# A change to a kernel

A Trainium2 kernel in raw Bass. Each change is traced through the code before it is run; then its result is given, and at the end why.

## The inputs

From the reference program:

~~~python
D_MODEL = 1024
BATCH = 1
SEQ = 256
DEPTH = 1
N_MEM = 256
D_MIX = D_MODEL
D_MLSTM = D_MIX // 2
N_MLSTM_HEADS = 4
MLSTM_HEAD_DIM = D_MLSTM // N_MLSTM_HEADS
MLSTM_CHUNK = 128
CONV_WIDTH = 5
D_GMLP = D_MIX - D_MLSTM
N_GMLP_GROUPS = 4
GMLP_GROUP_DIM = D_GMLP // N_GMLP_GROUPS
GMLP_CHUNK = 128
N_GATES = 4 * N_MLSTM_HEADS
PROJ_COLS = 4 * D_MLSTM + N_GATES + 2 * D_GMLP
N_XATTN_HEADS = 4
XATTN_HEAD_DIM = D_MODEL // N_XATTN_HEADS
N_EXPERT_GROUPS = 4
EXPERTS_PER_GROUP = 8
N_EXPERTS = N_EXPERT_GROUPS * EXPERTS_PER_GROUP
TOP_K_IN_GROUP = 2
D_EXPERT = D_MODEL // 2
MOE_BLOCK = 128
RMS_EPS = 1e-6
LN_EPS = 1e-5
NEG_INIT = -1e30
DEPTH_2 = 2
N_BRANCHES = 3
NORM_EPS = 1e-6
D_HYENA = 512
HYENA_EMB_DIM = 33
HYENA_FILTER_ORDER = 64
HYENA_FAST_DECAY_PCT = 0.3
HYENA_SLOW_DECAY_PCT = 1.5
HYENA_DECAY_TARGET = 1e-2
GLA_HEADS = 4
GLA_KEY_DIM = 512
GLA_VALUE_DIM = 512
GLA_HEAD_K = GLA_KEY_DIM // GLA_HEADS
GLA_HEAD_V = GLA_VALUE_DIM // GLA_HEADS
GLA_CHUNK = 64
def setup_inputs(seed=0):
    out = dict(first_inputs(seed))
    for name, value in second_inputs(seed + 1).items():
        if name != "x":
            out[name + "_2"] = value
    return out
def setup_inputs(seed=0):
    import zlib
    import numpy as np
    out = dict(_drawn_inputs(seed))
    spreads = {}
    factors = {'conv_b': 4.993, 'b_rg': 8.0, 'ln_v_b': 5.698}
    for name, (base, spread) in spreads.items():
        noise = np.random.default_rng([zlib.crc32(name.encode()), seed]).standard_normal(out[name].shape)
        drawn = base * np.exp(spread * noise) if base else spread * noise
        out[name] = jnp.asarray(drawn.astype(out[name].dtype))
    for name, factor in factors.items():
        out[name] = (out[name] * factor).astype(out[name].dtype)
    return out
~~~

## The kernel

This version passes the check below. Parts that the changes do not touch are left out, as marked.

~~~python
import concourse.bass as bass
from concourse import mybir
import contextlib
import numpy as np
F32 = mybir.dt.float32
F32R = mybir.dt.float32r
BF16 = mybir.dt.bfloat16
I32 = mybir.dt.int32
ALU = mybir.AluOpType
ACT = mybir.ActivationFunctionType
AX = mybir.AxisListType
T = 256
# ... lines 13 to 39 left out
N_PAR = _n
# ... lines 41 to 107 left out
class Signal:
    def __init__(self, nc, name, step=1):
        self.sem, self.step, self.n, self.at, self.known = nc.alloc_semaphore(name), step, 0, {}, False
    def up(self, *event):
        self.n += self.step
        if event:
            assert self.at.setdefault(event, self.n) == self.n, (self.sem.name, event)
        return self.sem, self.step
    def __getitem__(self, event):
        event = event if isinstance(event, tuple) else (event,)
# ... lines 118 to 124 left out
    def wait_ge(self, sem, value):
        if self.met.get(sem.name, 0) < value:
            self.met[sem.name] = value
            if self.engine:
                self.engine.wait_ge(sem, value)
    def then_inc(self, sem, step):
        return self
    def matmul(self, *a, **k):
        return self.engine.matmul(*a, **k) if self.engine else self
    def transpose(self, *a):
        return self.engine.transpose(*a) if self.engine else self
    def activation(self, *a, **k):
        return self.engine.activation(*a, **k) if self.engine else self
# ... lines 138 to 147 left out
    def tensor_reduce(self, *a):
        return self.engine.tensor_reduce(*a) if self.engine else self
# ... lines 150 to 196 left out
def homes():
# ... lines 198 to 206 left out
    assert u == U_B2 + R
# ... lines 208 to 210 left out
class Region:
    def __init__(self, nc, start, end):
        self.nc, self.o, self.end = nc, start, end
    def __call__(self, name, shape, dt=F32, keep=True):
# ... lines 215 to 218 left out
        if keep:
            self.o += (n + 31) // 32 * 32
        assert self.o <= self.end, (name, self.o, self.end)
        return t
class Memory:
    def __init__(self, nc):
        def at(name, shape, off, dt=F32):
            return nc.alloc_sbuf_tensor_at(name, shape, dt, offset=off)
        fix = Region(nc, BASE, 229344)
        self.X = fix("X", [128, 2, 1024])
        HA_AT = fix.o
        self.HA = fix("HA", [128, 8, 256], F32R)
        LA_AT = fix.o
        self.LA = fix("LA", [128, 8, 256], F32R)
        HB_AT = fix.o
        self.HB = fix("HB", [128, 8, 256], F32R)
        LB_AT = fix.o
        self.LB = fix("LB", [128, 8, 256], F32R)
        WH_AT = fix.o
        self.WH = fix("WH", [128, NH, 1024], F32R)
        self.PARS = fix("PARS", [128, N_PAR])
        self.CONS = fix("CONS", [128, N_CON])
        self.SM = fix("SM", [128, 240])
        self.CNT = fix("CNT", [128, 8], I32)
        self.JNK = fix("JNK", [128, 2, 512], BF16)
        self.DIAG = fix("DIAG", [128, 2, 128])
        self.RING = fix("RING", [128, R, 2048], keep=False)
        self.RINGL = fix("RINGL", [128, R, 2048], F32R)
        Z, ZEND = fix.o, fix.end
        self.P = [nc.alloc_psum_tensor(f"P{i}", [128, 512], F32) for i in range(8)]
# ... lines 249 to 282 left out
        assert WR_AT + 8192 <= K1_AT - 8192
# ... lines 284 to 295 left out
        assert z.o <= WF_AT
# ... lines 297 to 302 left out
        assert z.o == WR_AT
# ... lines 304 to 330 left out
        assert WF_AT + 4096 + 16384 <= K1_AT - 8192
        self.GF = at("GF", [128, 2, 512], GS_AT)
        self.HTF = at("HTF", [128, 4, 256], GS_AT + 4096)
        self.K0W = at("K0W", [128, 2, 2, 512], HA_AT)
        self.K0 = at("K0", [128, 2, 2, 512], HB_AT)
        z = Region(nc, LA_AT, LA_AT + 8192)
# ... lines 337 to 344 left out
        self.QPC = b2("QPC", [128, 2, 260])
        self.CVT = b2("CVT", [128, 2, 256])
        QT_AT = b2.o
# ... lines 348 to 382 left out
        assert SM_AT + 8192 <= K1_AT
        self.HH = at("HH", [128, 4, 256], OO_AT, F32R)
        self.HL = at("HL", [128, 4, 256], QT_AT, F32R)
        self.GB = at("GB", [128, 1024], LAB_AT)
        self.YB = at("YB", [128, 2, 1024], Z)
        self.FH = at("FH", [128, 4, 256], HB_AT, F32R)
        self.FL = at("FL", [128, 4, 256], HB_AT + 4096, F32R)
        self.GEL = at("GEL", [128, 2, 256], QT_AT)
        self.BN = at("BN", [128, 2, 512], SM_AT)
        self.BT = at("BT", [128, 4, 256], SM_AT + 4096)
        self.RAW = {}
# ... lines 394 to 399 stand in the diff
                          ("ez", K1_AT - 8192), ("ext", Z + 8192), ("eha", HA_AT), ("ela", LA_AT), ("ew0", WH_AT),
                          ("ew1", WH_AT + 8192), ("ew2", WH_AT + 16384)):
            self.slot[name] = at(name, [128, 2048], off)[:, :]
        self.free = {b: [] for b in range(8)}
        self.bank = {}
        self.held = set()
        self.turn, self.misc = 0, 0
    def con(self, name, a=0, b=None, p=128):
        c = CON[name]
        return self.CONS[0:p, c + a:c + (CON_WIDTH.get(name, 128) if b is None else b)]
    def par(self, name, i=0, p=128, p0=0):
        return self.PARS[p0:p0 + p, PAR[name] + i:PAR[name] + i + 1]
    def raw(self, c):
        return self.slot[self.home[c // 2]][:, (c % 2) * 1024:(c % 2) * 1024 + 1024]
    def lo(self, c):
        return self.RINGL[:, self.home[c // 2], (c % 2) * 1024:(c % 2) * 1024 + 1024]
    def hi(self, c):
        return self.WH[:, (c + 1) % NH if c < B2 else (c - B2) % NH, :]
    def next_bank(self, event, hold=False):
        while self.turn % 4 in self.held:
            self.turn += 1
        b = self.turn % 4
        self.turn += 1
        if hold:
            self.held.add(b)
        self.bank[event] = b
        return b
# ... lines 427 to 431 left out
        self.free = {b: [] for b in range(8)}
# ... lines 433 to 438 left out
class Operand:
    def __init__(self, hi, lo, hi_mark, lo_mark):
        self.hi, self.lo, self.hi_mark, self.lo_mark = hi, lo, hi_mark, lo_mark
class Signals:
    def __init__(self, nc):
# ... lines 444 to 447 left out
        self.stream = signal("stream")
# ... lines 449 to 455 left out
        self.hi = signal("hi")
# ... lines 457 to 460 left out
        self.evac = signal("evac")
        self.func = signal("func")
        self.gen_a = signal("gen_a")
        self.lo = signal("lo")
# ... lines 465 to 471 left out
        self.drain = signal("drain")
        self.vec = signal("vec")
        self.conv = signal("conv")
# ... lines 475 to 479 left out
        self.cleared_p = signal("cleared_p")
# ... lines 481 to 492 left out
    def lo_of(self, c):
        return self.lo_p if c in LOW_ON_POOL else self.lo
    def counted(self):
        for sig in self.every:
# ... lines 497 to 510 left out
def lo_half(e, m, s, c):
    e.wait_ge(*s.hi[c])
    e.tensor_tensor(m.lo(c), m.raw(c), plain(m.hi(c)), ALU.subtract).then_inc(*s.lo_of(c).up(c))
# ... lines 514 to 517 left out
def square(e, m, s, x, column, scale, *event, width=512):
    n = s.square.n
    e.wait_ge(s.square.sem, n - 1)
    e.activation(m.JNK[:, n % 2 if n > 1 else 0, 0:width], x, ACT.Square, bias=0.0, scale=scale,
                 accum_out=column).then_inc(*s.square.up(*event))
def mean_square(e, m, s, tag, t, n):
    square(e, m, s, m.X[:, t, n * 512:(n + 1) * 512], m.SM[:, 200 + 2 * t + n:201 + 2 * t + n], (1.0 / D) ** 0.5, tag, t, n)
# ... lines 525 to 552 left out
def rstd_diagonal(e, m, s, tag, t, before=None):
# ... lines 554 to 569 left out
        m.free[b] = [(s.norm_lo, (tag, t, 4 * i + 3))]
def norm_hi(e, m, s, tag, hi, gain, t, i):
    e.wait_ge(*s.turned[tag, t, i])
    for q in range(4):
        k = 4 * i + q
        e.activation(hi[:, k, t * 128:(t + 1) * 128], m.P[4 + 2 * t + i][:, q * 128:(q + 1) * 128], ACT.Copy,
                     scale=m.par(gain, k)).then_inc(*s.norm_hi.up(tag, t, k))
def norm_lo(e, m, s, tag, hi, lo, gain, t, i):
    ta = slice(t * 128, (t + 1) * 128)
    e.wait_ge(*s.norm_hi[tag, t, 4 * i + 3])
    for q in range(4):
        k = 4 * i + q
        e.scalar_tensor_tensor(lo[:, k, ta], m.P[4 + 2 * t + i][:, q * 128:(q + 1) * 128], m.par(gain, k),
                               plain(hi[:, k, ta]), ALU.mult, ALU.subtract).then_inc(*s.norm_lo.up(tag, t, k))
def normed(s, tag, hi, lo):
    return Operand(hi, lo, lambda k, t: (s.norm_hi, (tag, t, k)), lambda k, t: (s.norm_lo, (tag, t, k)))
def stream_t(e, m, s, c, a, freed, kt=8, parts=1):
    hi, lo = m.hi(c), m.lo(c)
    b = m.next_bank(c)
    e.wait_ge(*s.hi[c])
    for q in range(parts):
        out = m.P[b][:, q * 256:(q + 1) * 256]
        for k in range(kt):
            w = slice((q * kt + k) * 128, (q * kt + k + 1) * 128)
            for t in range(2):
                sig, event = a.hi_mark(k, t)
                e.wait_ge(*sig[event])
            for sig, event in m.free[b]:
                e.wait_ge(*sig[event])
            e.matmul(out, hi[:, w], a.hi[:, k, :], start=k == 0, stop=False)
            e.wait_ge(*s.lo_of(c)[c])
            e.matmul(out, lo[:, w], a.hi[:, k, :], start=False, stop=False)
            for t in range(2):
                sig, event = a.lo_mark(k, t)
                e.wait_ge(*sig[event])
# ... lines 605 to 610 stand in the diff
    for i in range(2):
        k = 2 * pairs[j] + i
        w = slice(i * 512, (i + 1) * 512)
        first, last = j == 0 and i == 0, j == 3 and i == 1
        e.wait_ge(*s.hi[c])
        sig, event = a.hi_mark(k, t)
        e.wait_ge(*sig[event])
        if first:
# ... lines 619 to 621 left out
        e.wait_ge(*s.lo_of(c)[c])
        e.matmul(m.P[b][:, :], a.hi[:, k, ta], lo[:, w], start=False, stop=False)
        sig, event = a.lo_mark(k, t)
        e.wait_ge(*sig[event])
        p = e.matmul(m.P[b][:, :], a.lo[:, k, ta], hi[:, w], start=False, stop=last)
    return p
def stream_rows(e, m, s, chunks, j, a, freed, pairs=(0, 1, 2, 3)):
    if j == 0:
        for t in range(2):
            m.next_bank((chunks[0], t), True)
    c = chunks[j]
    hi, lo = m.hi(c), m.lo(c)
    e.wait_ge(*s.hi[c])
    for i in range(2):
        k = 2 * pairs[j] + i
        w = slice(i * 512, (i + 1) * 512)
        for t in range(2):
            b = m.bank[chunks[0], t]
            ta = slice(t * 128, (t + 1) * 128)
            first, last = j == 0 and i == 0, j == 3 and i == 1
            sig, event = a.hi_mark(k, t)
# ... lines 643 to 647 left out
            e.wait_ge(*s.lo_of(c)[c])
            e.matmul(m.P[b][:, :], a.hi[:, k, ta], lo[:, w], start=False, stop=False)
            sig, event = a.lo_mark(k, t)
            e.wait_ge(*sig[event])
            p = e.matmul(m.P[b][:, :], a.lo[:, k, ta], hi[:, w], start=False, stop=last)
            if last and t == 0:
                p.then_inc(*s.stream.up("t0", c))
                m.held.discard(b)
                m.free[b] = [freed(0)]
    p.then_inc(*s.stream.up(c))
    if j == 3:
        m.held.discard(b)
        m.free[b] = [freed(1)]
def stream_tile(e, m, s, c0, j, t, a, freed, pairs=(0, 1, 2, 3)):
    if j == 0:
        m.next_bank((c0, t))
# ... lines 664 to 669 left out
    if j == 3:
        m.free[b] = [freed]
# ... lines 672 to 674 left out
def order(d, t):
    return slice(t * 128, t * 128 + 128) if d == 0 else slice(t * 128 + 127, (t * 128 - 1) if t else None, -1)
# ... lines 677 to 679 left out
def sync_start(e, m, s, A):
    e.dma_start(m.X[:, 0, :], A["x"][0]).then_inc(*s.x_in.up(0))
    e.dma_start(m.CONS[:, 0:128], A["con"][:, 0:128]).then_inc(*s.ident_in.up(0))
    e.dma_start(m.PARS[:, :], A["par"]).then_inc(*s.par_in.up(0))
    fetch(e, m, s, A, 0)
    e.dma_start(m.X[:, 1, :], A["x"][1]).then_inc(*s.x1_in.up(0))
# ... lines 686 to 700 left out
def gpsimd_start(e, m, s):
    e.memset(m.QP[:, :, :], 0.0).then_inc(*s.cleared_p.up("QP"))
    e.memset(m.V1[:, :, :, 128:130], 1.0).then_inc(*s.cleared_p.up("V1"))
    e.memset(m.ONEROW[:, :], 1.0).then_inc(*s.cleared_p.up("ONEROW"))
# ... lines 705 to 715 left out
def tensor_mixer(e, m, s):
    a = normed(s, "mix", m.HA, m.LA)
    norm_turn(e, m, s, "mix", m.X, 0)
    for j in range(3):
        stream_tile(e, m, s, 0, j, 0, a, None)
    norm_turn(e, m, s, "mix", m.X, 1)
# ... lines 722 to 724 left out
    stream_t(e, m, s, 4, a, (s.evac, ("gate", 3)))
# ... lines 726 to 728 left out
    stream_t(e, m, s, 5, a, (s.evac, ("qk", 0)))
    stream_rows(e, m, s, o_chunks, 0, a, o_freed)
    stream_t(e, m, s, 7, a, (s.evac, ("qk", 1)))
    stream_rows(e, m, s, o_chunks, 1, a, o_freed)
    norm_turn(e, m, s, "mem", m.MEM, 0)
    stream_t(e, m, s, 9, a, (s.evac, ("qk", 2)))
    norm_turn(e, m, s, "mem", m.MEM, 1)
    stream_rows(e, m, s, o_chunks, 2, a, o_freed)
    stream_t(e, m, s, 11, a, (s.evac, ("qk", 3)))
    stream_rows(e, m, s, o_chunks, 3, a, o_freed)
    mem = normed(s, "mem", m.HB, m.LB)
    for i in range(4):
        stream_t(e, m, s, QK_CHUNK[4 + i], a, (s.evac, ("qk", 4 + i)))
        stream_t(e, m, s, KX_CHUNK[i], mem, (s.evac, ("kx", i)))
# ... lines 743 to 745 left out
    for sig, event in m.free[7]:
# ... lines 747 to 752 left out
    m.free[7] = [(s.drain, ("columns",))]
    for j in range(4):
        stream_rows(e, m, s, (21, 22, 23, 24), j, a, lambda t: (s.evac, ("gv", t)))
    for i in range(4):
        stream_t(e, m, s, 25 + i, a, (s.evac, ("gu", i)))
    tensor_scores(e, m, s, 0)
    stream_t(e, m, s, 29, mem, (s.evac, ("kx", 4)))
    tensor_scores(e, m, s, 1)
    tensor_numerators(e, m, s, 0)
    stream_t(e, m, s, 30, mem, (s.evac, ("kx", 5)))
# ... lines 763 to 783 left out
    y = Operand(m.HA, m.LA, lambda k, t: (s.act_hi, ("y", k)), lambda k, t: (s.act_lo, ("y", k)))
# ... lines 785 to 790 left out
    for t in range(2):
        for j in range(4):
            if (t, j) == (1, 3):
                norm_turn(e, m, s, "xattn", m.X, 0)
            stream_tile(e, m, s, 43, j, t, y, (s.drain, ("mixed", t, 1)), pairs=WO_PAIRS)
def tensor_scores(e, m, s, h):
    e.wait_ge(*s.func["silu", h // 2 * 2])
    e.wait_ge(*s.func["silu", 4 + h // 2 * 2])
    for sig, event in m.free[4]:
        e.wait_ge(*sig[event])
    for t in range(2):
        ta = slice(t * 128, (t + 1) * 128)
# ... lines 803 to 806 left out
    m.free[4] = [(s.drain, ("weights", h))]
    e.wait_ge(*s.vec["nc"])
    for sig, event in m.free[5]:
# ... lines 810 to 813 left out
    p.then_inc(*s.product.up("gate rows", h))
    m.free[5] = [(s.drain, ("exponents", h))]
def tensor_numerators(e, m, s, h):
    r, b = h % 2, m.next_bank(("caug", h))
    e.wait_ge(*s.drain["kw", h])
    e.wait_ge(*s.cleared_p["V1"])
    for sig, event in m.free[b]:
# ... lines 821 to 825 left out
    m.free[b] = [(s.evac, ("caug", h))]
    e.wait_ge(*s.drain["weights", h])
    for sig, event in m.free[6]:
# ... lines 829 to 833 left out
    m.free[6] = [(s.drain, ("outs", h))]
    for sig, event in m.free[7]:
# ... lines 836 to 838 left out
    m.free[7] = [(s.drain, ("inters", h))]
def tensor_inter(e, m, s, h):
    e.wait_ge(*s.evac["caug", h])
    for d in range(2):
        tb = slice((1 - d) * 128, (1 - d) * 128 + 128)
        p = e.matmul(m.P[7][:, 130 + d * 130:259 + d * 130], m.QK[:, h, tb], m.CA[:, h % 2, d, 0:129], start=True, stop=True)
    p.then_inc(*s.product.up("inter", h))
def tensor_heads(e, m, s, p_):
    b = m.next_bank(("heads", p_))
    e.wait_ge(*s.vec["heads", p_])
    for sig, event in m.free[b]:
# ... lines 850 to 855 left out
    m.free[b] = [(s.act_lo, ("y", 2 * p_ + 1))]
def tensor_spatial(e, m, s, half):
    b = m.next_bank(("spatial", half))
    e.wait_ge(*s.w_s_in[0])
    for sig, event in m.free[b]:
# ... lines 861 to 869 left out
    m.free[b] = [(s.drain, ("gmlp", 2 * half + 1))]
def scalar_mixer(e, m, s):
# ... lines 872 to 878 left out
    norm_hi(e, m, s, "mix", m.HA, "g_mix", 0, 0)
# ... lines 880 to 882 left out
    norm_hi(e, m, s, "mix", m.HA, "g_mix", 0, 1)
# ... lines 884 to 886 left out
    norm_hi(e, m, s, "mix", m.HA, "g_mix", 1, 0)
    norm_hi(e, m, s, "mix", m.HA, "g_mix", 1, 1)
# ... lines 889 to 892 left out
    for kind in range(4):
        e.activation((m.IG if kind < 2 else m.FG)[:, kind % 2, :], m.P[m.bank[4]][32 * kind:32 * kind + 4, 0:256],
                     ACT.Identity, bias=m.par("gate_b", p=4, p0=32 * kind), scale=1.0).then_inc(*s.evac.up("gate", kind))
# ... lines 896 to 925 left out
    e.wait_ge(*s.evac["gate", 3])
# ... lines 927 to 930 left out
    e.activation(rt, rt, ACT.Ln, bias=1.0).then_inc(*s.func.up("log f"))
# ... lines 932 to 940 left out
    for d in range(2):
        ta, tb = slice(d * 128, d * 128 + 128), slice((1 - d) * 128, (1 - d) * 128 + 128)
        e.activation(m.KWR[:, d, :], m.IG[:, d, ta], ACT.Exp, bias=at_end(m.NC, d, d)).then_inc(*s.func.up("kwr", d))
        e.activation(m.SI[:, d, :], m.NC[:, d, tb], ACT.Exp, bias=m.SM[0:4, 16 + d:17 + d]).then_inc(*s.func.up("si", d))
# ... lines 945 to 1024 left out
    norm_hi(e, m, s, "xattn", m.HA, "g_xattn", 0, 0)
    norm_hi(e, m, s, "xattn", m.HA, "g_xattn", 0, 1)
# ... lines 1027 to 1030 left out
def scalar_conv_in(e, m, s, i):
    bank = m.P[m.bank[QK_CHUNK[i]]]
    e.wait_ge(*s.stream[QK_CHUNK[i]])
    e.wait_ge(*s.cleared_p["QP"])
    if i > 1:
        e.wait_ge(*s.conv[i - 2])
    e.activation(m.QP[:, i % 2, 2:258], bank[:, 0:256], ACT.Copy).then_inc(*s.evac.up("qp", i))
    e.activation(m.QK[:, i, :], bank[:, 0:256], ACT.Identity, bias=m.par("conv_b", i),
                 scale=m.par("conv_w", 16 + i)).then_inc(*s.evac.up("qk", i))
# ... lines 1040 to 1047 left out
def scalar_silu(e, m, s, i):
    e.wait_ge(*s.conv[i + 1])
# ... lines 1050 to 1079 left out
def scalar_heads(e, m, s, p):
    e.wait_ge(*s.turn["heads", p])
    e.wait_ge(*s.stream[28])
    for q in (2 * p, 2 * p + 1):
        e.activation(m.HA[:, q, :], m.P[m.bank["heads", p]][:, (q % 2) * 256:(q % 2) * 256 + 256], ACT.Copy,
                     scale=m.par("g_head", q)).then_inc(*s.act_hi.up("y", q))
def scalar_gated(e, m, s, half):
    e.wait_ge(*s.stream[28])
    for g in (2 * half, 2 * half + 1):
        e.wait_ge(*s.drain["gmlp", g])
        e.activation(m.HA[:, 4 + g, :], m.GU[:, g, :], ACT.Copy).then_inc(*s.act_hi.up("y", 4 + g))
def vector_mixer(e, m, s):
# ... lines 1092 to 1103 left out
    norm_lo(e, m, s, "mix", m.HA, m.LA, "g_mix", 0, 0)
    e.wait_ge(*s.x1_in[0])
    vector_square(e, m, s, 1)
    norm_lo(e, m, s, "mix", m.HA, m.LA, "g_mix", 0, 1)
# ... lines 1108 to 1114 left out
    norm_lo(e, m, s, "mix", m.HA, m.LA, "g_mix", 1, 0)
    norm_lo(e, m, s, "mix", m.HA, m.LA, "g_mix", 1, 1)
# ... lines 1117 to 1143 left out
    e.wait_ge(*s.cleared_p["ONEROW"])
# ... lines 1145 to 1224 left out
    norm_lo(e, m, s, "xattn", m.HA, m.LA, "g_xattn", 0, 0)
    norm_lo(e, m, s, "xattn", m.HA, m.LA, "g_xattn", 0, 1)
def vector_square(e, m, s, t):
    e.tensor_tensor_reduce(m.JNK[:, 1, :], m.X[:, t, 512:1024], m.X[:, t, 512:1024], 1.0 / D, 0.0, ALU.mult, ALU.add,
# ... lines 1229 to 1234 left out
def vector_conv(e, m, s, i):
    out = m.QK[:, i, :]
    e.wait_ge(*s.evac["qk", i])
    for j in (0, 1, 3, 4):
        if j:
            e.wait_ge(*s.conv.now)
        e.scalar_tensor_tensor(out, m.QP[:, i % 2, j:j + 256], m.par("conv_w", 8 * j + i), out, ALU.mult,
                               ALU.add).then_inc(*(s.conv.up(i) if j == 4 else s.conv.up()))
# ... lines 1243 to 1252 left out
def vector_weights(e, m, s, h):
    r = h % 2
    e.wait_ge(*s.product["gate rows", h])
# ... lines 1256 to 1271 left out
    for d in range(2):
        c = slice(d * 256, d * 256 + 256)
# ... lines 1274 to 1307 left out
def vector_heads(e, m, s, p):
    e.wait_ge(*s.act_hi["y", 2 * p + 1])
    for q in (2 * p, 2 * p + 1):
        e.scalar_tensor_tensor(m.LA[:, q, :], m.P[m.bank["heads", p]][:, (q % 2) * 256:(q % 2) * 256 + 256],
                               m.par("g_head", q), plain(m.HA[:, q, :]), ALU.mult, ALU.subtract).then_inc(*s.act_lo.up("y", q))
def vector_gated(e, m, s, half):
# ... lines 1314 to 1318 left out
    for g in (2 * half, 2 * half + 1):
        e.wait_ge(*s.act_hi["y", 4 + g])
        e.tensor_tensor(m.LA[:, 4 + g, :], m.GU[:, g, :], plain(m.HA[:, 4 + g, :]),
                        ALU.subtract).then_inc(*s.act_lo.up("y", 4 + g))
def vector_residual(e, m, s, tag, t, half, b, c):
    v = m.X[:, t, half * 512:(half + 1) * 512]
# ... lines 1325 to 1360 left out
def tensor_attend(e, m, s):
    mem = normed(s, "mem", m.HB, m.LB)
    a = normed(s, "xattn", m.HA, m.LA)
    stream_t(e, m, s, 47, mem, (s.evac, ("kx", 6)))
    norm_turn(e, m, s, "xattn", m.X, 1)
    stream_t(e, m, s, 48, mem, (s.evac, ("kx", 7)))
    b = m.next_bank("bias")
    e.wait_ge(*s.vec["bias diagonal"])
    for sig, event in m.free[b]:
        e.wait_ge(*sig[event])
    e.matmul(m.P[b][:, 0:36], m.con("ones", p=36), m.BRD[:, :], start=True, stop=True).then_inc(*s.product.up("bias"))
    m.free[b] = [(s.drain, ("bias",))]
    queries = lambda i: stream_t(e, m, s, 49 + i, a, (s.evac, ("qx", i)))
# ... lines 1374 to 1409 left out
    m.free[b] = [(s.evac, ("att exp", h))]
def tensor_att_turn(e, m, s, h):
    e.wait_ge(*s.vec["att", h])
    for sig, event in m.free[6]:
# ... lines 1414 to 1419 left out
    m.free[6] = [(s.drain, ("att turned", h))]
# ... lines 1421 to 1423 left out
    for sig, event in m.free[7]:
# ... lines 1425 to 1430 left out
    m.free[7] = [(s.act_lo, ("att", 2 * h + 1))]
def scalar_attend(e, m, s):
    scalar_keys_x(e, m, s, 6)
    e.wait_ge(*s.stream[46])
    norm_hi(e, m, s, "xattn", m.HA, "g_xattn", 1, 0)
    norm_hi(e, m, s, "xattn", m.HA, "g_xattn", 1, 1)
# ... lines 1437 to 1475 left out
def scalar_att_exp(e, m, s, h):
# ... lines 1477 to 1480 left out
    for t in range(2):
        p = e.activation(m.PX[:, h % 2, t, :], m.P[4 + h % 2][:, t * 256:(t + 1) * 256], ACT.Exp, bias=sm[:, 2 + t:3 + t],
# ... lines 1483 to 1489 left out
def vector_attend(e, m, s):
# ... lines 1491 to 1493 left out
    e.tensor_scalar(m.BRD[:, :], m.con("ident", 0, 36, p=36), m.par("br", p=36), None,
                    ALU.mult).then_inc(*s.vec.up("bias diagonal"))
# ... lines 1496 to 1498 left out
    e.wait_ge(*s.product["bias"])
    e.tensor_copy(m.BRB[:, :], m.P[m.bank["bias"]][:, 0:36]).then_inc(*s.drain.up("bias"))
# ... lines 1501 to 1532 left out
def vector_att_softmax(e, m, s, h):
# ... lines 1534 to 1536 left out
    e.tensor_reduce(sm[:, 0:2], m.P[b][:, :].rearrange("p (t m) -> p t m", t=2), AX.X, ALU.max).then_inc(*s.vec.up("att top", h))
# ... lines 1538 to 1555 left out
def tensor_route_lower(e, m, s):
    for t in range(2):
        e.wait_ge(*s.drain["attended", t, 0])
    for i in range(2):
        b = 4 + i
        for sig, event in m.free[b]:
            e.wait_ge(*sig[event])
        for q in range(2):
            for t in range(2):
                k = 2 * i + q
                p = e.transpose(m.P[b][:, q * 256 + t * 128:q * 256 + t * 128 + 128], m.X[:, t, k * 128:(k + 1) * 128],
                                m.con("ident"))
        p.then_inc(*s.turn.up("route", i))
        m.free[b] = [(s.act_lo, ("route", 2 * i + 1))]
def tensor_route_upper(e, m, s, t):
    e.wait_ge(*s.drain["attended", t, 1])
    for i in range(2):
        b = 6 - 2 * t + i
        for sig, event in m.free[b]:
            e.wait_ge(*sig[event])
        for q in range(2):
            k = 4 + 2 * i + q
            p = e.transpose(m.P[b][:, q * 128:(q + 1) * 128], m.X[:, t, k * 128:(k + 1) * 128], m.con("ident"))
        p.then_inc(*s.turn.up("route", t, i))
        m.free[b] = [(s.act_lo, ("route", 5 + 2 * i, t))]
def tensor_route(e, m, s):
    b = m.next_bank("logits")
    assert b != 1
    out = m.P[b][0:36, 0:256]
    e.wait_ge(*s.vec["wrl"])
    for sig, event in m.free[b]:
        e.wait_ge(*sig[event])
    for k in range(8):
        if k < 4:
            hi, lo = m.RXH[:, k, :], m.RXL[:, k, :]
            e.wait_ge(*s.act_lo["route", k])
        else:
            hi, lo = m.RUH[:, k - 4, :], m.RUL[:, k - 4, :]
# ... lines 1594 to 1599 left out
        p = e.matmul(out, m.WRH[:, k, :], lo, start=False, stop=k == 7)
        if k % 4 == 3:
            p.then_inc(*s.product.up("logits", k))
    m.free[b] = [(s.evac, ("logits",))]
    e.wait_ge(*s.evac["logits"])
    for sig, event in m.free[1]:
# ... lines 1606 to 1617 left out
    m.free[1] = [(s.count, ("ready",))]
def scalar_route_lower(e, m, s):
    for i in range(2):
# ... lines 1621 to 1623 left out
        for q in range(2):
            k = 2 * i + q
            e.activation(m.RXH[:, k, :], m.P[4 + i][:, q * 256:(q + 1) * 256], ACT.Copy,
                         scale=m.par("g_moe", k)).then_inc(*s.act_hi.up("route", k))
def scalar_route_upper(e, m, s, t, q):
    k = 4 + q
    e.wait_ge(*s.turn["route", t, 1])
    e.activation(m.RUH[:, q, t * 128:(t + 1) * 128], m.P[6 - 2 * t + q // 2][:, (q % 2) * 128:(q % 2) * 128 + 128], ACT.Copy,
                 scale=m.par("g_moe", k)).then_inc(*s.act_hi.up("route", k, t))
def scalar_route(e, m, s):
# ... lines 1634 to 1641 left out
    e.activation(m.NHI[:, 0, :], m.X[:, 0, :], ACT.Copy, scale=m.SM[:, 12:13]).then_inc(*s.norm_hi.up("moe", 0))
# ... lines 1643 to 1645 left out
    e.activation(m.NHI[:, 1, :], m.X[:, 1, :], ACT.Copy, scale=m.SM[:, 13:14]).then_inc(*s.norm_hi.up("moe", 1))
# ... lines 1647 to 1652 left out
def gpsimd_route(e, m, s):
    e.wait_ge(*s.scale["moe", 1])
    e.wait_ge(*s.product["logits", 3])
    e.tensor_tensor(m.XN[:, :], m.X[:, 1, :], m.SM[:, 13:14].broadcast_to([128, 1024]), ALU.mult).then_inc(*s.gained.up("xn"))
# ... lines 1657 to 1671 left out
def vector_route_lower(e, m, s):
    for i in range(2):
        for q in range(2):
            k = 2 * i + q
            e.wait_ge(*s.act_hi["route", 2 * i + 1])
            e.scalar_tensor_tensor(m.RXL[:, k, :], m.P[4 + i][:, q * 256:(q + 1) * 256], m.par("g_moe", k),
                                   plain(m.RXH[:, k, :]), ALU.mult, ALU.subtract).then_inc(*s.act_lo.up("route", k))
def vector_route_upper(e, m, s, t, q):
    k, ta = 4 + q, slice(t * 128, (t + 1) * 128)
    e.wait_ge(*s.act_hi["route", 5 + q // 2 * 2, t])
    e.scalar_tensor_tensor(m.RUL[:, q, ta], m.P[6 - 2 * t + q // 2][:, (q % 2) * 128:(q % 2) * 128 + 128],
                           m.par("g_moe", k), plain(m.RUH[:, q, ta]), ALU.mult, ALU.subtract).then_inc(*s.act_lo.up("route", k, t))
def max_of(e, s, a, top, tag):
    e.tensor_reduce(top, a, AX.X, ALU.max).then_inc(*s.vec.up("top", tag))
# ... lines 1686 to 1693 left out
def first_of(e, s, rest, index, tag):
    e.wait_ge(*s.vec["numbered", tag])
    e.tensor_reduce(index, rest, AX.X, ALU.min).then_inc(*s.vec.up("first", tag))
# ... lines 1697 to 1701 left out
def vector_route(e, m, s):
# ... lines 1703 to 1709 left out
    e.scalar_tensor_tensor(m.NLO[:, 0, :], m.X[:, 0, :], m.SM[:, 12:13], plain(m.NHI[:, 0, :]), ALU.mult,
# ... lines 1711 to 1713 left out
    e.wait_ge(*s.drain["bias"])
# ... lines 1715 to 1754 left out
def vector_route_weights(e, m, s):
# ... lines 1756 to 1762 left out
    e.tensor_reduce(qd, tm, AX.X, ALU.add).then_inc(*s.vec.up("expert gap"))
    e.wait_ge(*s.func["group exp"])
    e.tensor_reduce(pt, tmg, AX.X, ALU.add).then_inc(*s.vec.up("group sum"))
# ... lines 1766 to 1844 left out
        for sig, event in m.free[b]:
# ... lines 1846 to 1849 left out
        m.free[b] = [(s.evac, ("hidden", g))]
# ... lines 1851 to 1859 left out
def tensor_prepare(e, m, s, G, step):
    if step in (2, 3, 4, 5):
# ... lines 1862 to 1866 left out
        for sig, event in m.free[b]:
            e.wait_ge(*sig[event])
        for k in (2 * q, 2 * q + 1):
            out, kc = m.P[b][:, (k % 2) * 256:(k % 2) * 256 + 256], slice(k * 128, (k + 1) * 128)
# ... lines 1871 to 1874 left out
        m.free[b] = [(s.drain, ("xt", G, q))]
# ... lines 1876 to 1878 left out
        for sig, event in m.free[b]:
# ... lines 1880 to 1883 left out
        m.free[b] = [(s.evac, ("swt", G, step - 7))]
# ... lines 1885 to 1889 left out
    for sig, event in m.free[which]:
# ... lines 1891 to 1899 left out
        m.free[which] = [(s.drain, ("hidden", g))] if which else [(s.evac, ("silu", g))]
# ... lines 1901 to 1906 left out
        for sig, event in m.free[2 + n]:
# ... lines 1908 to 1913 left out
        m.free[2], m.free[3] = [(s.evac, ("y", g))], [(s.drain, ("y", g))]
# ... lines 1915 to 1925 left out
    for sig, event in m.free[b]:
# ... lines 1927 to 1929 left out
    m.free[b] = [(s.drain, ("moe", g, t, n))]
# ... lines 1931 to 1939 left out
        for sig, event in m.free[b]:
# ... lines 1941 to 1943 left out
        m.free[b] = [(s.drain, ("sine", l, i))]
# ... lines 1945 to 1949 left out
        for sig, event in m.free[b]:
# ... lines 1951 to 1953 left out
        m.free[b] = [(s.drain, ("taps", l, t, n))]
# ... lines 1955 to 1959 left out
        for sig, event in m.free[b]:
# ... lines 1961 to 1968 left out
        m.free[b] = [(s.evac, ("filter", l, kind, h))]
# ... lines 1970 to 1973 left out
        for sig, event in m.free[b]:
# ... lines 1975 to 1977 left out
        m.free[b] = [(s.drain, ("gain", n))]
# ... lines 1979 to 2033 left out
def vector_experts(e, m, s):
    vector_prepare(e, m, s, 0, 1)
    most = route_row(m, 6, 1)
    e.tensor_reduce(most, m.P[1][:, 192:224], AX.X, ALU.max).then_inc(*s.count.up("most"))
# ... lines 2038 to 2072 left out
def vector_prepare(e, m, s, G, step):
    pair = slice(4 * G, 4 * G + 4)
# ... lines 2075 to 2107 left out
def vector_combine_part(e, m, s, g, t, n):
    v = m.X[:, t, n * 512:(n + 1) * 512]
# ... lines 2110 to 2210 left out
def scalar_general(e, m, s):
    e.wait_ge(*s.count["ready"])
    with e.overflow(m.CNT[0:1, 0:1], CAP):
        e.wait_ge(*s.gen_p["rows"])
        for k in range(8):
            p = e.activation(m.H32[:, k, :], m.P[k // 2][:, (k % 2) * 256:(k % 2) * 256 + 256], ACT.Copy, scale=m.par("g_moe", k))
        p.then_inc(*s.gen_a.up("rows"))
        for ex in range(32):
# ... lines 2219 to 2221 left out
            p.then_inc(*s.gen_a.up("gate", ex))
# ... lines 2223 to 2227 left out
def vector_general(e, m, s):
    e.wait_ge(*s.count["ready"])
    with e.overflow(m.CNT[0:1, 0:1], CAP):
# ... lines 2231 to 2236 left out
        for ex in range(32):
            e.wait_ge(*s.gen_a["gate", ex])
# ... lines 2239 to 2248 left out
            for t in range(2):
                for n in range(2):
                    v = m.X[:, t, n * 512:(n + 1) * 512]
# ... lines 2252 to 2258 left out
def up_chunk(l, i):
    c = chunk_of(l, "ffn", 4)
    return c + i + max(0, i - 4) + max(0, min(i, 20) - 2)
def down_chunk(l, i):
    return up_chunk(l, i + 2) + (1 if i + 2 < 4 else 2) if i < 18 else chunk_of(l, "ffn", 62 + i - 18)
# ... lines 2264 to 2290 left out
def sync_end(e, m, s, A):
    for t in range(2):
        for n in range(2):
            w = slice(n * 512, (n + 1) * 512)
            e.wait_ge(*s.resid[1, 1, t, n])
            e.dma_start(A["out"][0, t * 128:(t + 1) * 128, w], m.X[:, t, w]).then_inc(*s.out.up(t, n))
    e.wait_ge(*s.out.now)
def raw_turn(e, m, s, tag, t, marks):
    for i in range(2):
        b = 4 + 2 * t + i
        sig, event = marks[i]
        e.wait_ge(*sig[event])
        for sig, event in m.free[b]:
            e.wait_ge(*sig[event])
        for q in range(4):
            k = 4 * i + q
            p = e.transpose(m.P[b][:, q * 128:(q + 1) * 128], m.X[:, t, k * 128:(k + 1) * 128], m.con("ident"))
        p.then_inc(*s.turned.up("raw " + tag, t, i))
        m.free[b] = [(s.norm_lo, ("raw " + tag, t, 4 * i + 3))]
# ... lines 2310 to 2316 left out
def tensor_layer(e, m, s, l):
    mix, ffn = f"mix{l}", f"ffn{l}"
    chunk = lambda name, i=0: chunk_of(l, name, i)
    raw = normed(s, "raw " + mix, *m.RAW[mix])
    a = normed(s, mix, m.HA, m.LA)
# ... lines 2322 to 2331 left out
    norm_turn(e, m, s, mix, m.X, 0)
    step(1)
    norm_turn(e, m, s, mix, m.X, 1)
    step(2)
    step(3)
    for i in range(4):
        stream_t(e, m, s, chunk("pool", i), a, (s.evac, ("px", l, i)))
    q = lambda h: stream_t(e, m, s, head_chunk(l, 0, h), a, (s.evac, ("q", l, h)))
    k = lambda h: stream_t(e, m, s, head_chunk(l, 1, h), a, (s.evac, ("k", l, h)))
    hyena = lambda i: stream_t(e, m, s, chunk("hy", i), a, (s.evac, ("hy", l, i)))
    q(0)
    k(0)
    stream_t(e, m, s, chunk("lr"), a, (s.evac, ("lr", l)))
# ... lines 2345 to 2361 left out
    gate = lambda which, i: stream_t(e, m, s, chunk(which, 3 * (i // 2) + i % 2), a, (s.evac, ("sigmoid", l, which, i)))
# ... lines 2363 to 2365 left out
    branch = lambda which, x, p: stream_t(e, m, s, chunk(which, 3 * p + 2), x,
                                          (s.merged if which == "pb" else s.drain, (l, which, p)), kt=4, parts=2)
    gate("pb", 0)
    gate("pb", 1)
    tensor_gla_turn(e, m, s, l)
    branch("pb", pool, 0)
    for p in range(1, 4):
        gate("pb", 2 * p)
        gate("pb", 2 * p + 1)
        branch("pb", pool, p)
    tensor_spectrum(e, m, s, l, 0)
    gate("gb", 0)
    gate("gb", 1)
    tensor_spectrum(e, m, s, l, 1)
    branch("gb", gla, 0)
    gate("gb", 2)
    gate("gb", 3)
    branch("gb", gla, 1)
    gate("gb", 4)
    gate("gb", 5)
    tensor_wave(e, m, s, l)
    branch("gb", gla, 2)
    gate("gb", 6)
    gate("gb", 7)
    branch("gb", gla, 3)
    for p in range(4):
        gate("hb", 2 * p)
        gate("hb", 2 * p + 1)
# ... lines 2394 to 2403 left out
    a = normed(s, ffn, m.HA, m.LA)
    for j in range(2):
        m.next_bank(("bt", l, j), True)
    for t in range(2):
        for j in range(4):
            if (t, j) == (0, 3):
                raw_turn(e, m, s, ffn, 1, [(s.resid, (l, 0, 1, n)) for n in range(2)])
            if (t, j) == (1, 1):
                norm_turn(e, m, s, ffn, m.X, 0)
            if (t, j) == (1, 2):
                norm_turn(e, m, s, ffn, m.X, 1)
            if (t, j) == (1, 3):
# ... lines 2416 to 2426 stand in the diff
            p.then_inc(*s.stream.up(down_chunk(l, i - 2)))
    for t, j in ((0, 0), (0, 1), (0, 2), (1, 0), (0, 3), (1, 1), (1, 2), (1, 3)):
        p = tensor_down_tile(e, m, s, l, 18 + j, t)
        if j == 3:
            m.free[4 + 2 * t] = [(s.drain, ("post", l, 1, t, 0))]
            m.free[5 + 2 * t] = [(s.drain, ("post", l, 1, t, 1))]
        if t == 1:
            p.then_inc(*s.stream.up(down_chunk(l, 18 + j)))
# ... lines 2435 to 2440 left out
        for sig, event in m.free[6 + i]:
# ... lines 2442 to 2454 left out
        for sig, event in m.free[b]:
# ... lines 2456 to 2458 left out
        m.free[b] = [(s.drain, ("decay", l, t, d))]
# ... lines 2460 to 2462 left out
        for sig, event in m.free[b]:
# ... lines 2464 to 2469 left out
        m.free[b] = [(s.evac, ("gla k", l, h, d))]
# ... lines 2471 to 2473 left out
    for sig, event in m.free[5]:
# ... lines 2475 to 2479 left out
    for sig, event in m.free[4]:
# ... lines 2481 to 2490 left out
    m.free[4] = [(s.drain, ("gla scores", l, h))]
# ... lines 2492 to 2498 left out
    m.free[5] = [(s.evac, ("gla state", l, h))]
def tensor_gla_out(e, m, s, l, h):
    hc = slice(h * 128, (h + 1) * 128)
# ... lines 2502 to 2514 left out
        for sig, event in m.free[4 + t]:
# ... lines 2516 to 2522 left out
        for sig, event in m.free[6 + i]:
# ... lines 2524 to 2535 left out
        for sig, event in m.free[b]:
# ... lines 2537 to 2540 left out
        m.free[b] = [(s.drain, ("spectrum", l, h, kind))]
# ... lines 2542 to 2544 left out
        for sig, event in m.free[4 + i]:
# ... lines 2546 to 2566 left out
def tensor_down_tile(e, m, s, l, i, t):
    c, ta = down_chunk(l, i), slice(t * 128, (t + 1) * 128)
    for n in range(2):
        b, w = 4 + 2 * t + n, slice(n * 512, (n + 1) * 512)
# ... lines 2571 to 2578 left out
        e.wait_ge(*s.lo_of(c)[c])
        p = e.matmul(m.P[b][:, :], m.FH[:, i % 4, ta], m.lo(c)[:, w], start=False, stop=i == 21)
# ... lines 2581 to 2590 left out
    hi = m.RAW[tag][0]
    norm_hi(e, m, s, "raw " + tag, hi, gain, t, 0)
    norm_hi(e, m, s, "raw " + tag, hi, gain, t, 1)
def scalar_norm(e, m, s, tag, gain, t):
    norm_hi(e, m, s, tag, m.HA, gain, t, 0)
    norm_hi(e, m, s, tag, m.HA, gain, t, 1)
def scalar_layer(e, m, s, l):
    mix, ffn = f"mix{l}", f"ffn{l}"
    chunk = lambda name, i=0: chunk_of(l, name, i)
    before = (l - 1, 1)
# ... lines 2601 to 2645 left out
    for i in range(4):
# ... lines 2647 to 2649 left out
        e.wait_ge(*s.cleared_p["PXP", l])
# ... lines 2651 to 2656 left out
    e.activation(m.LRT[:, :], m.P[m.bank[c]][:, 0:256], ACT.Identity, bias=m.con("lrone"),
                 scale=1.0).then_inc(*s.evac.up("lr", l))
    for i in range(2):
        e.wait_ge(*s.product["pool", l, i])
        for g in (2 * i, 2 * i + 1):
            e.activation(m.PH[:, g, :], m.P[6 + i][:, (g % 2) * 256:(g % 2) * 256 + 256], ACT.Copy,
                         scale=m.par(f"pool_s{l}", g)).then_inc(*s.act_hi.up("pool", l, g))
    e.preload_act_table_set("natural_log_exp_and_others")
    scalar_query(e, m, s, l, 1)
    for t in range(2):
# ... lines 2667 to 2670 left out
        e.activation(v, v, ACT.Ln, bias=1.0).then_inc(*s.func.up("log decay", l, t))
# ... lines 2672 to 2712 left out
    for i in range(2):
        e.wait_ge(*s.turn["gla", l, i])
        for h in (2 * i, 2 * i + 1):
            e.activation(m.GH[:, h, :], m.P[6 + i][:, (h % 2) * 256:(h % 2) * 256 + 256], ACT.Copy,
                         scale=m.par(f"gla_norm{l}")).then_inc(*s.act_hi.up("gla", l, h))
# ... lines 2718 to 2761 left out
            scalar_norm(e, m, s, ffn, f"ffn_pre{l}", 0)
            hi_until(e, m, s, chunk("ffn", 6))
            scalar_norm(e, m, s, ffn, f"ffn_pre{l}", 1)
    for i in range(22):
        c, r = up_chunk(l, i), i % 2
        hi_until(e, m, s, c + 5)
        if i == 0:
            for j in range(2):
# ... lines 2770 to 2783 stand in the diff
        e.wait_ge(*s.conv["ffn", l, i])
        if i > 1:
            e.wait_ge(*s.act_lo["ffn", l, i - 2])
        e.activation(m.GEL[:, r, :], m.CVT[:, r, :], ACT.Gelu).then_inc(*s.func.up("gelu", l, i))
        e.wait_ge(*s.drain["gated", l, i])
        if i > 3:
            e.wait_ge(*s.stream[down_chunk(l, i - 4)])
        e.activation(m.FH[:, i % 4, :], m.GEL[:, r, :], ACT.Copy).then_inc(*s.act_hi.up("ffn", l, i))
# ... lines 2792 to 2828 left out
def hyena_part(m, i):
    return m.X0[:, i, :] if i < 4 else m.ZV[:, i - 4, :] if i < 8 else m.CVT[:, i % 2, :]
def scalar_hyena(e, m, s, l, i):
    c = chunk_of(l, "hy", i)
    bank = m.P[m.bank[c]]
    hi_until(e, m, s, c + 5)
    e.wait_ge(*s.stream[c])
    e.wait_ge(*s.cleared_p["QPC", l, 0])
    if i > 1:
        e.wait_ge(*s.conv["hy", l, i - 2])
    e.activation(m.QPC[:, i % 2, 2:258], bank[:, 0:256], ACT.Copy).then_inc(*s.evac.up("hy in", l, i))
    if i > 9:
        e.wait_ge(*s.vec["zv", l, i - 2])
    e.activation(hyena_part(m, i), bank[:, 0:256], ACT.Identity, bias=m.par(f"hcb{l}", i),
                 scale=m.par(f"hcw{l}", 12 + i)).then_inc(*s.evac.up("hy", l, i))
# ... lines 2844 to 2863 left out
def gpsimd_layer(e, m, s, l):
# ... lines 2865 to 2868 left out
    e.memset(m.ATT[:, :, :], 0.0).then_inc(*s.cleared_p.up("ATT", l))
    e.memset(m.PXP[:, :, 0:8], 0.0)
    e.memset(m.PXP[:, :, 264:272], 0.0).then_inc(*s.cleared_p.up("PXP", l))
# ... lines 2872 to 2875 left out
    e.memset(m.QPC[:, :, :], 0.0).then_inc(*s.cleared_p.up("QPC", l, 0))
    for g in range(4):
        n, step, src = 272, 1, m.PXP[:, g, :]
        e.wait_ge(*s.evac["px", l, g])
        e.wait_ge(*s.cleared_p["PXP", l])
# ... lines 2881 to 2901 left out
    e.memset(m.QPC[:, :, :], 0.0).then_inc(*s.cleared_p.up("QPC", l, 1))
# ... lines 2903 to 2917 left out
def vector_raw(e, m, s, tag, gain, t):
    hi, lo = m.RAW[tag]
    norm_lo(e, m, s, "raw " + tag, hi, lo, gain, t, 0)
    norm_lo(e, m, s, "raw " + tag, hi, lo, gain, t, 1)
def vector_norm(e, m, s, tag, gain, t):
    norm_lo(e, m, s, tag, m.HA, m.LA, gain, t, 0)
    norm_lo(e, m, s, tag, m.HA, m.LA, gain, t, 1)
# ... lines 2925 to 2929 left out
def vector_post_tile(e, m, s, l, w, t, bank):
# ... lines 2931 to 2937 left out
    for n in range(2):
        x = m.X[:, t, n * 512:(n + 1) * 512]
# ... lines 2940 to 2944 left out
def vector_layer(e, m, s, l):
    mix, ffn = f"mix{l}", f"ffn{l}"
# ... lines 2947 to 2982 left out
    for g in range(4):
        e.wait_ge(*s.act_hi["pool", l, g // 2 * 2 + 1])
        e.scalar_tensor_tensor(m.PL[:, g, :], m.P[6 + g // 2][:, (g % 2) * 256:(g % 2) * 256 + 256],
                               m.par(f"pool_s{l}", g), plain(m.PH[:, g, :]), ALU.mult,
# ... lines 2987 to 3014 left out
    for h in range(4):
        e.wait_ge(*s.act_hi["gla", l, h // 2 * 2 + 1])
        e.scalar_tensor_tensor(m.GL[:, h, :], m.P[6 + h // 2][:, (h % 2) * 256:(h % 2) * 256 + 256], m.par(f"gla_norm{l}"),
# ... lines 3018 to 3052 left out
        if t:
            vector_raw(e, m, s, ffn, f"ffn_pre{l}", 1)
        vector_norm_root(e, m, s, ffn, t, mix)
        vector_scale(e, m, s, ffn, t)
    lo_until(e, m, s, chunk("ffn", 5))
    vector_norm(e, m, s, ffn, f"ffn_pre{l}", 0)
    lo_until(e, m, s, chunk("ffn", 6))
    vector_norm(e, m, s, ffn, f"ffn_pre{l}", 1)
# ... lines 3061 to 3077 stand in the diff
        e.wait_ge(*s.act_hi["ffn", l, i])
        e.tensor_tensor(m.FL[:, i % 4, :], m.GEL[:, r, :], plain(m.FH[:, i % 4, :]),
                        ALU.subtract).then_inc(*s.act_lo.up("ffn", l, i))
        if i == 3:
            vector_halve_gain(e, m, s, l, 1)
        if 1 < i < 20:
            lo_until(e, m, s, down_chunk(l, i - 2) + 5)
    lo_until(e, m, s, chunk("ffn", 66))
    vector_post(e, m, s, l, 1, 0, 0, m.P[4])
# ... lines 3087 to 3094 left out
def vector_final_norm(e, m, s):
# ... lines 3096 to 3106 left out
    for n in range(2):
        for t in range(2):
            mean, y, a, r = rstd_columns(m, t, 200)
            x = m.X[:, t, n * 512:(n + 1) * 512]
# ... lines 3111 to 3122 left out
def vector_hyena(e, m, s, l, i):
# ... lines 3124 to 3126 left out
    for j in (0, 2):
        if j:
            e.wait_ge(*s.conv.now)
        e.scalar_tensor_tensor(out, m.QPC[:, i % 2, j + 1:j + 257], m.par(f"hcw{l}", 12 * j + i), out, ALU.mult,
                               ALU.add).then_inc(*(s.conv.up("hy", l, i) if j else s.conv.up()))
    if i > 7:
        e.wait_ge(*s.conv["hy", l, i])
# ... lines 3134 to 3157 left out
def vector_gla_weights(e, m, s, l, h):
    sv = m.P[4][:, 0:384].rearrange("p (t c) -> p t c", t=2)
    e.wait_ge(*s.product["gla scores", l, h])
    e.wait_ge(*s.cleared_p["ATT", l])
# ... lines 3162 to 3165 left out
    for lo in (0, 64):
        p = e.tensor_tensor(m.ATT[lo:lo + 64, :, lo:lo + 64], m.ATT[lo:lo + 64, :, lo:lo + 64], m.AT2[lo:lo + 64, :, :], ALU.add)
# ... lines 3168 to 3233 left out
def program(nc, A):
# ... lines 3235 to 3257 left out
    assert all(sig.n == sig.total for sig in s.every)
def host_arrays(I):
# ... lines 3260 to 3301 left out
        at = lambda n: c0 + L_AT[n]
# ... lines 3303 to 3322 left out
        up, dn = I["ffn_w_up_2"][l], kt(I["ffn_w_down_2"][l])
# ... lines 3324 to 3342 left out
    par = np.zeros((128, N_PAR), np.float32)
    def vec(name, v):
        v = v.reshape(-1, 128).T if v.size >= 128 else v.reshape(-1, 1)
        par[:v.shape[0], PAR[name]:PAR[name] + v.shape[1]] = v
    for n in ("g_mix", "g_mem", "g_xattn", "g_moe", "g_head", "conv_w", "conv_b"):
        vec(n, I[n][0])
    for i, kind in enumerate((0, 2, 1, 3)):
        par[32 * i:32 * i + 4, PAR["gate_b"]] = I["gate_b"][0][4 * kind:4 * kind + 4]
    par[0:36, PAR["br"]] = np.concatenate([I["b_rg"][0], I["b_re"][0]])
    vec("gfin", I["g_final"])
    for l in range(2):
# ... lines 3354 to 3357 left out
        for i, n in enumerate(("b1", "freq1", "b2", "freq2")):
            par[0:64, PAR[f"hf{l}"] + i] = I[f"hy_filt_{n}_2"][l]
# ... lines 3360 to 3362 left out
        vec(f"fcb{l}", I["ffn_conv_b_2"][l])
    out = {
        "x": I["x"][0].reshape(2, 128, 1024), "mem": I["mem"][0].reshape(2, 128, 1024), "ws": ws, "par": par,
# ... lines 3366 to 3388 left out
~~~

## The check

Each version is built for the chip and then run in the instruction-level simulator with its race detector on. The run must end, and the outputs must be finite and agree with the reference within bounds. A version can fail by a data race, a semaphore race, a deadlock, NaN or inf, wrong values, a read of memory that it has not written, or a refusal by the build. The simulator fills memory that was never written with NaN and refuses most reads of bytes that still belong to an earlier tile. The race detector takes semaphore waits and drains, with what follows from them, as order. Queue order serves between TensorE's matmuls and transposes, except in the row-tile case below; on another engine it does not order a compute instruction's write after an earlier compute instruction's read, whatever the distance. It also counts as data races, when nothing orders them, two engines on one PSUM bank and 32-partition quadrant, reads included; two matmuls from different row tiles of one tiling mode into one bank and quadrant; and two Pool instructions in which different Q7 cores both read or both write the same 16 partitions, the cores being counted from each operand's start partition. A wait on an engine's compute instruction covers its earlier compute instructions. Most reads of SBUF or PSUM bytes last written under another tensor's name are refused, padding included.

## Change 1, to the kernel above

~~~diff
--- before.py
+++ after.py
@@ -394,6 +394,9 @@
         for tag, hi_at, lo_at in (("mix0", Z, Z + 8192), ("ffn0", QE_AT, Z + 8192), ("mix1", Z + 8192, Z + 16384),
                                   ("ffn1", QE_AT, Z + 8192)):
             self.RAW[tag] = (at("rh_" + tag, [128, 8, 256], hi_at, F32R), at("rl_" + tag, [128, 8, 256], lo_at, F32R))
+        self.BG = at("BG", [128, 256], QT_AT + 2048)
+        self.A2 = at("A2", [128, 2, 8, 256], HA_AT, F32R)
+        assert LA_AT == HA_AT + 8192
         self.home, self.follow = homes()
         self.slot = {i: self.RING[:, i, :] for i in range(R)}
         for name, off in (("ek1", K1_AT), ("ef2", WF_AT + 8192), ("ef1", WF_AT), ("ewr", WR_AT), ("egs", Z + 20480),
@@ -605,6 +608,24 @@
             p = e.matmul(out, hi[:, w], a.lo[:, k, :], start=False, stop=k == kt - 1)
     p.then_inc(*s.stream.up(c))
     m.free[b] = [freed]
+def stream_wide(e, m, s, c, a, both, freed):
+    hi, lo = m.hi(c), m.lo(c)
+    b = m.next_bank(c)
+    e.wait_ge(*s.hi[c])
+    for k in range(8):
+        w = slice(k * 128, (k + 1) * 128)
+        for t in range(2):
+            for sig, event in (a.hi_mark(k, t), a.lo_mark(k, t)):
+                e.wait_ge(*sig[event])
+        for sig, event in m.free[b]:
+            e.wait_ge(*sig[event])
+        e.matmul(m.P[b][:, :].rearrange("p (h t) -> p h t", h=2), hi[:, w], both[:, :, k, :], start=k == 0, stop=k == 7)
+        e.wait_ge(*s.lo_of(c)[c])
+        p = e.matmul(m.P[b][:, 0:256], lo[:, w], a.hi[:, k, :], start=False, stop=k == 7)
+    p.then_inc(*s.stream.up(c))
+    m.free[b] = [freed]
+def two_sums(bank):
+    return bank[:, :].rearrange("p (h t) -> p t h", h=2)
 def rows_part(e, m, s, c, j, t, b, a, pairs):
     hi, lo = m.hi(c), m.lo(c)
     ta = slice(t * 128, (t + 1) * 128)
@@ -2416,11 +2437,11 @@
                 tensor_ffn_turn(e, m, s, l, 0)
             stream_tile(e, m, s, chunk("ffn"), j, t, raw, (s.evac, ("bn", l, t)))
     for i in range(22):
-        stream_t(e, m, s, up_chunk(l, i), a, (s.evac, ("up", l, i)))
+        stream_wide(e, m, s, up_chunk(l, i), a, m.A2, (s.drain, ("up", l, i)))
         if i == 0:
             tensor_ffn_turn(e, m, s, l, 1)
         if i > 3:
-            stream_t(e, m, s, up_chunk(l, i) + 1, a, (s.drain, ("gated", l, i)))
+            stream_wide(e, m, s, up_chunk(l, i) + 1, a, m.A2, (s.drain, ("up gate", l, i)))
         if 1 < i < 20:
             for t in range(2):
                 p = tensor_down_tile(e, m, s, l, i - 2, t)
@@ -2770,14 +2791,10 @@
                 e.wait_ge(*s.turn["bt", l, j])
                 e.activation(m.BT[:, 2 * j:2 * j + 2, :], m.P[m.bank["bt", l, j]][:, :].rearrange("p (k t) -> p k t", k=2),
                              ACT.Copy).then_inc(*s.evac.up("bt", l, j))
-        e.wait_ge(*s.stream[c])
-        e.wait_ge(*s.cleared_p["QPC", l, 1])
-        if i > 1:
-            e.wait_ge(*s.conv["ffn", l, i - 2])
-        e.activation(m.QPC[:, r, 2:258], m.P[m.bank[c]][:, 0:256], ACT.Copy).then_inc(*s.evac.up("up in", l, i))
+        e.wait_ge(*s.drain["up", l, i])
         if i > 1:
             e.wait_ge(*s.func["gelu", l, i - 2])
-        e.activation(m.CVT[:, r, :], m.P[m.bank[c]][:, 0:256], ACT.Identity, bias=m.par(f"fcb{l}", i),
+        e.activation(m.CVT[:, r, :], m.QPC[:, r, 2:258], ACT.Identity, bias=m.par(f"fcb{l}", i),
                      scale=m.par(f"fcw{l}", 22 + i)).then_inc(*s.evac.up("up", l, i))
         if i == 0:
             e.preload_act_table_set("gelu_and_others")
@@ -3061,17 +3078,26 @@
     for i in range(22):
         c, r = up_chunk(l, i), i % 2
         lo_until(e, m, s, c + 5)
+        e.wait_ge(*s.stream[c])
+        e.wait_ge(*s.cleared_p["QPC", l, 1])
+        if i > 1:
+            e.wait_ge(*s.conv["ffn", l, i - 2])
+        e.tensor_reduce(m.QPC[:, r, 2:258], two_sums(m.P[m.bank[c]]), AX.X, ALU.add).then_inc(*s.drain.up("up", l, i))
         for j in (0, 2):
             e.wait_ge(*(s.conv.now if j else s.evac["up", l, i]))
             e.scalar_tensor_tensor(m.CVT[:, r, :], m.QPC[:, r, j + 1:j + 257], m.par(f"fcw{l}", 22 * j + i), m.CVT[:, r, :],
                                    ALU.mult, ALU.add).then_inc(*(s.conv.up("ffn", l, i) if j else s.conv.up()))
-        e.wait_ge(*s.func["gelu", l, i])
         if i < 4:
             e.wait_ge(*s.evac["bt", l, i // 2])
             b = m.BT[:, i, :]
         else:
+            b = m.BG[:, :]
             e.wait_ge(*s.stream[c + 1])
-            b = m.P[m.bank[c + 1]][:, 0:256]
+            if i > 4:
+                e.wait_ge(*s.drain["gated", l, i - 1])
+            e.tensor_reduce(b, two_sums(m.P[m.bank[c + 1]]), AX.X, ALU.add).then_inc(*s.drain.up("up gate", l, i))
+            e.wait_ge(*s.drain["up gate", l, i])
+        e.wait_ge(*s.func["gelu", l, i])
         e.tensor_tensor(m.GEL[:, r, :], b, m.GEL[:, r, :], ALU.mult).then_inc(*s.drain.up("gated", l, i))
         if i > 3:
             e.wait_ge(*s.stream[down_chunk(l, i - 4)])
~~~

### Trace

1. The hunks, in order.
- Memory: adds `BG` [128, 256] fp32 at `QT_AT + 2048`, and `A2` [128, 2, 8, 256] F32R at `HA_AT`, with `assert LA_AT == HA_AT + 8192`.
- New `stream_wide`: per k, one matmul into all 512 columns of bank `b` with moving operand `both[:, :, k, :]`, and one into columns 0:256 with `a.hi[:, k, :]`. It uses `s.hi`, `s.lo_of(c)`, `s.stream` and `m.free[b]`. New `two_sums` views a bank as [128, 256, 2].
- `tensor_layer`: both FFN up streams call `stream_wide` with `m.A2`. The banks are now freed by `s.drain["up", l, i]` and `s.drain["up gate", l, i]`.
- `scalar_layer`: the QPC copy and its waits (`stream[c]`, `cleared_p["QPC", l, 1]`, `conv[i-2]`) are removed. `CVT` is now computed from `QPC[:, r, 2:258]` after `drain["up", l, i]`.
- `vector_layer`: a `tensor_reduce` from PSUM into `QPC`, another into `BG`, and the gelu wait moves down.

2. Layout of `A2`. `HA` is [128, 8, 256] at 4 bytes, 8192 bytes per partition, a multiple of 32, so `LA_AT = HA_AT + 8192` and the assert holds. `A2[:, 0]` covers the bytes of `HA` and `A2[:, 1]` those of `LA`. `both[:, :, k, :]` steps 2048 elements between halves and holds 2 × 256 = 512 moving elements. That is within one row of `A2` (4096 elements) and within the 512 limit.

3. Who writes the bytes that `both` reads, and under which name? In the FFN, `scalar_norm(e, m, s, ffn, f"ffn_pre{l}", t)` calls `norm_hi(e, m, s, tag, m.HA, ...)`, which writes `hi[:, k, t * 128:(t + 1) * 128]` under the name "HA". `vector_norm` calls `norm_lo(..., m.HA, m.LA, ...)`, which writes under the name "LA". `at` allocates a separately named tensor: `nc.alloc_sbuf_tensor_at(name, shape, dt, offset=off)`. The diff mentions `m.A2` only as the `both` argument, so no instruction writes under "A2". The name is new, so the lines left out, which predate the change, cannot write it either.

For l = 0, i = 0, k = 0, `stream_wide` waits for `norm_hi[ffn0, t, 0]` and `norm_lo[ffn0, t, 0]` for both t. It then reads `A2[:, :, 0, :]`: bytes `HA_AT + 0..1023` last written as "HA", and `HA_AT + 8192..9215` last written as "LA". The waits give order but do not change the name. The check refuses most reads of bytes last written under another tensor's name. This read is the first new matmul to execute, on every schedule.

4. PSUM flags. At k = 0 `start=True` covers the whole bank, columns 0:512, on all four quadrants. The Trainium skill, PSUM — Partial Sum Buffer, states that the first matmul clears the written-bits of the bank and that later ones add where the bit is set. Columns 0:256 then collect hi·hi + lo·hi and columns 256:512 collect hi·lo. These are the three terms of `stream_t`.

At k = 7 the wide matmul has `stop=True`, and the narrow one follows with `start=False, stop=True` into columns 0:256. The same page says `last_mm` has no observable effect on trn2, so the chip still accumulates. The builder's handling of a matmul after a stop is not printed, so this stays a possible refusal and is not established.

5. Reduction. In `two_sums`, `"p (h t) -> p t h"` with h = 2 gives shape [128, 256, 2], with the innermost step 256. Reducing over X adds column t and column 256 + t, giving 256 values for `QPC[:, r, 2:258]`. There is one PSUM input on VectorE, fp32, which is legal. The sum matches the old 0:256 result.

6. Bank safety. ScalarE no longer reads bank `c`, and VectorE is its only reader, after `e.wait_ge(*s.stream[c])`. The next TensorE use waits on `m.free[b]`, which is `drain["up", l, i]`, raised by that reduce. For the gate bank, `drain["up gate", l, i]` is raised for i = 4..21, which matches `if i > 3` on the tensor side. Both banks are released by their last reader.

7. `QPC` slot r. For i = 0 and 1 the reduce waits `cleared_p["QPC", l, 1]`, and the padding columns come from that memset. For i = 2 the earlier readers of slot 0 are the two conv instructions of i = 0 and the ScalarE Identity of i = 0. The wait `conv["ffn", l, 0]` covers both conv instructions. The first of them waited on `evac["up", l, 0]`, so the ScalarE read is covered too. For i = 21 the same chain runs through `conv[19]`. The conv reads of `QPC` follow `evac["up", l, i]`, which follows `drain["up", l, i]`, so the read comes after the write.

8. `CVT` slot r on ScalarE, which lost its `conv[i-2]` wait. The new wait `drain["up", l, i]` is raised by an instruction that waited `conv[i-2]`, so the order survives. `func["gelu", l, i - 2]` still covers the Gelu read. For i < 2, the old waits on `stream[c]` and `cleared_p` are inherited through the same reduce.

9. `BG`. `GEL` is [128, 2, 256] fp32 at `QT_AT`, 2048 bytes, so `BG` occupies `QT_AT + 2048..3071`, just past it. `BG` is written by the reduce before it is read, under its own name, with the wait `drain["up gate", l, i]` between. The next write (i > 4) waits `drain["gated", l, i - 1]`, which is raised by the previous reader.

`HL` at `QT_AT` (4096 bytes) also spans these bytes. Its last reads are matmuls in left-out lines. The first `BG` write waits `stream[c + 1]`, a later TensorE instruction, which covers earlier matmuls. Other tenants of that range are in lines left out.

10. Deadlock. Take i = 4 as a middle trip. TensorE issues up(4), gate(4), then the down tiles of index 2, which need the FH/FL writes of i = 2. VectorE at trip 4 waits `stream[c]` after `lo_until(c + 5)`. The old VectorE code already depended on `stream[c]` at that point, through `evac["up"]`. The new earlier wait on `stream[c + 1]` needs only the lo half of c + 1, already issued, and a bank freed by an earlier trip's reduce. At i = 21 the pattern is the same without down tiles. No cycle forms.

11. Weighing. Steps 5 to 10 close on printed waits, and the arithmetic is equivalent to the old three-term sum. Step 4 leaves a possible build objection that no printed line supports. Step 3 is certain on every schedule: `both[:, :, k, :]` reads through "A2" bytes last written as "HA" and "LA", at the first wide matmul of layer 0's FFN. The forecast is a refused read of bytes held under another tensor's name.

Verdict before the run: it reads memory that it has not written, or goes out of bounds (chance of passing: 6 in 100).

### Result

The version read memory that it had not written, or went out of bounds.

~~~text
RuntimeError: Attempt to read data for sbuf tensor A2_193 (id: 150) accessed memory that's potentially conflicting with
  - HA_50 (line 218, 
~~~

## Why change 1 failed

Another version passed the same check. Against the failing version:

~~~diff
--- before.py
+++ after.py
@@ -227,9 +227,8 @@
         fix = Region(nc, BASE, 229344)
         self.X = fix("X", [128, 2, 1024])
         HA_AT = fix.o
-        self.HA = fix("HA", [128, 8, 256], F32R)
-        LA_AT = fix.o
-        self.LA = fix("LA", [128, 8, 256], F32R)
+        self.A2 = fix("A2", [128, 2, 8, 256], F32R)
+        self.HA, self.LA, LA_AT = self.A2[:, 0, :, :], self.A2[:, 1, :, :], HA_AT + 8192
         HB_AT = fix.o
         self.HB = fix("HB", [128, 8, 256], F32R)
         LB_AT = fix.o
@@ -395,8 +394,6 @@
                                   ("ffn1", QE_AT, Z + 8192)):
             self.RAW[tag] = (at("rh_" + tag, [128, 8, 256], hi_at, F32R), at("rl_" + tag, [128, 8, 256], lo_at, F32R))
         self.BG = at("BG", [128, 256], QT_AT + 2048)
-        self.A2 = at("A2", [128, 2, 8, 256], HA_AT, F32R)
-        assert LA_AT == HA_AT + 8192
         self.home, self.follow = homes()
         self.slot = {i: self.RING[:, i, :] for i in range(R)}
         for name, off in (("ek1", K1_AT), ("ef2", WF_AT + 8192), ("ef1", WF_AT), ("ewr", WR_AT), ("egs", Z + 20480),
@@ -619,7 +616,7 @@
                 e.wait_ge(*sig[event])
         for sig, event in m.free[b]:
             e.wait_ge(*sig[event])
-        e.matmul(m.P[b][:, :].rearrange("p (h t) -> p h t", h=2), hi[:, w], both[:, :, k, :], start=k == 0, stop=k == 7)
+        e.matmul(m.P[b][:, :].rearrange("p (h t) -> p h t", h=2), hi[:, w], both[:, :, k, :], start=k == 0, stop=False)
         e.wait_ge(*s.lo_of(c)[c])
         p = e.matmul(m.P[b][:, 0:256], lo[:, w], a.hi[:, k, :], start=False, stop=k == 7)
     p.then_inc(*s.stream.up(c))
~~~

The rule comes from the check and the message: most reads of bytes last written under another tensor's name are refused, and this one was. `self.A2 = at("A2", [128, 2, 8, 256], HA_AT, F32R)` allocates a second named tensor over the 16384 bytes per partition of `HA` and `LA`. `norm_hi` and `norm_lo` write those bytes as "HA" and "LA", and nothing writes as "A2". The first wide matmul of `stream_wide` reads `both[:, :, k, :]` through "A2", so the simulator reports `A2_193` conflicting with `HA_50`. The message is cut short after that entry.

In the kernel before the change, the matmuls read `a.hi` and `a.lo`, under the names that wrote them.

The repair allocates `fix("A2", [128, 2, 8, 256], F32R)` once, makes `HA` and `LA` the views `self.A2[:, 0, :, :]` and `self.A2[:, 1, :, :]`, and drops the `at("A2", ...)` alias. Writer and reader then share one name. Addresses and waits are unchanged, so the repair does not change the data read.

The code shows that only the checker objects to this read: the bytes hold the intended halves, and the `a.hi_mark` and `a.lo_mark` waits order them. A chip run of either version is not run.

The trace in hindsight. Step 3 decided it, by tracing the writers of `both[:, :, k, :]` to the names "HA" and "LA". Its ranges recount: 256 × 4 = 1024 bytes at `HA_AT` and at `HA_AT + 8192`.

Step 4 left open a build refusal for a matmul after `stop=True`. The version built and reached the simulator, so there was none. The passing version sets `stop=False` on that wide matmul, so whether the simulator accepts the other form through k = 7 is not run.

Step 9 (tenants of `QT_AT + 2048`, last reads of `HL`) and step 10 (`lo_until`) rested on left-out lines. The passing version keeps `BG` and those waits, which settles them for the simulator only.

To carry over. When a change adds a tensor with `at(...)` over existing buffers in order to read them as one operand, check that some instruction writes those bytes under the new name before the first read. Correct addresses and waits do not satisfy this check; slices of one allocation do.
